# A change to a kernel

A Trainium2 kernel in raw Bass. Each change is traced through the code before it is run; then its result is given, and at the end why.

## The inputs

From the reference program:

~~~python
D_MODEL = 1024
BATCH = 1
SEQ = 512
DEPTH = 2
HEAD_DIM = 64
N_HEADS_A = D_MODEL // (2 * HEAD_DIM)
N_KV_GROUPS = 2
HEADS_PER_GROUP = N_HEADS_A // N_KV_GROUPS
A_WIDTH = N_HEADS_A * HEAD_DIM
KV_WIDTH = N_KV_GROUPS * HEAD_DIM
ROPE_DIM = HEAD_DIM // 4
ROPE_THETA = 500000.0
CMP_BLOCK = 32
CMP_STRIDE = 16
CMP_HIDDEN = 2 * HEAD_DIM
SEL_BLOCK = 64
SEL_TOPK = 16
WINDOW = 512
Q_CHUNK = 128
N_BRANCH = 3
CONV_WIDTH = 3
B_WIDTH = D_MODEL - A_WIDTH
P_IN = A_WIDTH + 6 * KV_WIDTH + N_BRANCH * N_HEADS_A + 3 * B_WIDTH
POOL_WINDOWS = (2, 4, 8, 16)
POOL_GROUP = D_MODEL // len(POOL_WINDOWS)
D_FF = 2816
N_EVEN = (DEPTH + 1) // 2
N_ODD = DEPTH // 2
EPS = 1e-6
NEG = -1e30
kernel_name = 'hybrid_nsa_shortconv_pool_macaron'
_drawn_inputs = setup_inputs
def setup_inputs(seed: int = 0) -> dict:
    key = jax.random.key(seed)
    ks = jax.random.split(key, 20)
    f32 = jnp.float32
    def nrm(k, shape, fan_in):
        return jax.random.normal(k, shape, f32) * (fan_in ** -0.5)
    def gain(k, shape):
        return 1.0 + 0.02 * jax.random.normal(k, shape, f32)
    x = jax.random.normal(ks[0], (BATCH, SEQ, D_MODEL), f32)
    positions = jnp.broadcast_to(jnp.arange(SEQ, dtype=jnp.int32), (BATCH, SEQ))
    return {
        'x': x,
        'positions': positions,
        'ffn_norm': gain(ks[1], (DEPTH, 2, D_MODEL)),
        'ffn_w_gate': nrm(ks[2], (DEPTH, 2, D_MODEL, D_FF), D_MODEL),
        'ffn_w_up': nrm(ks[3], (DEPTH, 2, D_MODEL, D_FF), D_MODEL),
        'ffn_w_down': nrm(ks[4], (DEPTH, 2, D_FF, D_MODEL), D_FF),
        'mix_norm': gain(ks[5], (DEPTH, D_MODEL)),
        'hyb_w_in': nrm(ks[6], (N_EVEN, D_MODEL, P_IN), D_MODEL),
        'hyb_q_norm': gain(ks[7], (N_EVEN, HEAD_DIM)),
        'hyb_k_norm': gain(ks[8], (N_EVEN, N_BRANCH, HEAD_DIM)),
        'hyb_cmp_pos': 0.02 * jax.random.normal(ks[9], (N_EVEN, 2, CMP_BLOCK, HEAD_DIM), f32),
        'hyb_cmp_w1': nrm(ks[10], (N_EVEN, 2, CMP_BLOCK * HEAD_DIM, CMP_HIDDEN), CMP_BLOCK * HEAD_DIM),
        'hyb_cmp_w2': nrm(ks[11], (N_EVEN, 2, CMP_HIDDEN, HEAD_DIM), CMP_HIDDEN),
        'hyb_conv_w': nrm(ks[12], (N_EVEN, CONV_WIDTH, B_WIDTH), CONV_WIDTH),
        'hyb_w_out': nrm(ks[13], (N_EVEN, A_WIDTH + B_WIDTH, D_MODEL), A_WIDTH + B_WIDTH),
        'pool_w': nrm(ks[14], (N_ODD, len(POOL_WINDOWS), POOL_GROUP, POOL_GROUP), POOL_GROUP),
        'pool_scale': 0.5 + 0.05 * jax.random.normal(ks[15], (N_ODD, D_MODEL), f32),
    }
def setup_inputs(seed=0):
    import zlib
    import numpy as np
    out = dict(_drawn_inputs(seed))
    spreads = {}
    factors = {'ffn_norm': 3.444,
     'hyb_q_norm': 8.0,
     'hyb_k_norm': 8.0,
     'hyb_cmp_pos': 8.0,
     'pool_scale': 8.0}
    for name, (base, spread) in spreads.items():
        noise = np.random.default_rng([zlib.crc32(name.encode()), seed]).standard_normal(out[name].shape)
        drawn = base * np.exp(spread * noise) if base else spread * noise
        out[name] = jnp.asarray(drawn.astype(out[name].dtype))
    for name, factor in factors.items():
        out[name] = (out[name] * factor).astype(out[name].dtype)
    return out
~~~

## The kernel

This version passes the check below. Parts that the changes do not touch are left out, as marked.

~~~python
from contextlib import ExitStack
import numpy as np
import concourse.bass as bass
from concourse import mybir
F32 = mybir.dt.float32
F32R = mybir.dt.float32r
BF16 = mybir.dt.bfloat16
I32 = mybir.dt.int32
ALU = mybir.AluOpType
ACT = mybir.ActivationFunctionType
AX_X = mybir.AxisListType.X
P = 128
T = 512
D = 1024
KD = D // P
# ... lines 16 to 18 left out
DH = 64
HEADS = 8
NQ = 4
NC = 31
NCP = 32
EPS = 1e-6
NEG = -1e30
TE = T + 16
# ... lines 27 to 43 left out
for ffn in range(4):
# ... lines 45 to 48 left out
    DMAS[U_LOOP + 4 * u] = 2
for u in range(KD):
    DMAS[U_OUT + u] = 3
def landed_by(n):
    return 16 * sum(DMAS[m] for m in range(n % 4, n + 1, 4))
# ... lines 54 to 59 stand in the diff
AUX = ["gains", "rows", "pos", "rot_ks", "rot_kw", "t_vs", "t_vw", "t_gates", "rot_q0", "rot_q1", "rot_q2", "w2", "rot_kc",
       "t_vc", "rot_q3"]
LAST_P = 24
OUT_AFTER = ((0, 1), (2, 3), (4, 5), (6, 7))
OUT_PARTS = ((0, 2), (2, 4), (4, 6), (6, 7), (7, 8))
R_FFN, R_MIX, R_PSC, R_CONV, R_QN, R_KN, R_POS, N_ROWS = 0, 32, 48, 56, 68, 69, 72, 104
C_ID, C_ONE, C_BLK, C_ROT, C_MASK = 0, 128, 256, 384, 512
C_CMASK = 640
C_FREQ = 768
C_VALID = 769
C_POOL = 770
N_CONST = C_POOL + 64
# ... lines 72 to 108 left out
def build(nc, A, out):
    with ExitStack() as ctx:
        def sb(name, shape, dt=F32, where=ctx):
            return where.enter_context(nc.sbuf_tensor(name, shape, dt))
        def sem(name):
            return ctx.enter_context(nc.semaphore(name))
        consts = sb("consts", [P, N_CONST])
        ident_b = sb("ident_b", [P, P], BF16)
        ones_r = sb("ones_r", [P, P], F32R)
        mask_b = sb("mask_b", [P, P + NQ * NCP], BF16)
        cols = sb("cols", [P, N_ROWS])
        x_t = sb("x_t", [P, KD * T])
        with ExitStack() as before_output:
            xg_hi = sb("xg_hi", [P, KD * T], F32R, before_output)
        out_rows = sb("out_rows", [P, NQ, D])
        xg_lo = sb("xg_lo", [P, KD * T], F32R)
        raw = sb("raw", [P, 4, KH2 * P])
        w_hi = sb("w_hi", [P, 2, KH2 * P], F32R)
        w_lo = sb("w_lo", [P, 2, KH2 * P], F32R)
        with ExitStack() as at_sums:
            ss_parts = sb("ss_parts", [P, 2, T], F32R, at_sums)
        work = sb("work", [P, 2, T])
        scratch = sb("scratch", [P, 4, T])
        work2, sq, ss, ms = (scratch[:, i, :] for i in range(4))
        rstd = sb("rstd", [P, T])
        cos_t = sb("cos_t", [P, TE])
# ... lines 135 to 140 stand in the diff
            rows = sb("rows", [N_ROWS, P], F32, once)
            x_in = sb("x_in", [P, NQ, D], F32, once)
            pos_i = sb("pos_i", [1, T], I32, once)
            pos_f = sb("pos_f", [1, T], F32, once)
        with ExitStack() as ffn_ctx:
            act_hi = sb("act_hi", [P, KF * T], F32R, ffn_ctx)
            act_lo = sb("act_lo", [P, KF * T], F32R, ffn_ctx)
        with ExitStack() as mix_ctx:
            def mb(name, shape, dt=F32):
                return sb(name, shape, dt, mix_ctx)
            qf = mb("qf", [P, NQ * T])
# ... lines 152 to 177 left out
        with ExitStack() as pool_ctx:
            h_pad = sb("h_pad", [P, KD, TE], F32, pool_ctx)
            sums_v = [sb(f"sums_v{i}", [P, 2, TE], F32, pool_ctx) for i in range(2)]
            sums_p = [sb(f"sums_p{i}", [P, 2, TE], F32, pool_ctx) for i in range(2)]
        ps_s = ctx.enter_context(nc.psum_tensor("ps_s", [P, 4, T], F32))
        ps_y = ctx.enter_context(nc.psum_tensor("ps_y", [P, 2, T], F32))
        ps_stat = ctx.enter_context(nc.psum_tensor("ps_stat", [P, T], F32))
        ps_aux = ctx.enter_context(nc.psum_tensor("ps_aux", [P, T], F32))
        raw_landed = [sem(f"raw_landed{i}") for i in range(4)]
        const_landed = sem("const_landed")
# ... lines 188 to 194 stand in the diff
        rows_turned = sem("rows_turned")
        x_turned = sem("x_turned")
        consts_cast = sem("consts_cast")
        x_ready = sem("x_ready")
        xg_hi_ready = sem("xg_hi_ready")
        xg_lo_ready = sem("xg_lo_ready")
        sq_ready = sem("sq_ready")
        ss_step = sem("ss_step")
        ss_hi_ready = sem("ss_hi_ready")
        ss_lo_ready = sem("ss_lo_ready")
        stat_done = sem("stat_done")
        ms_ready = sem("ms_ready")
        root_ready = sem("root_ready")
# ... lines 208 to 210 left out
        a_ready = sem("a_ready")
        act_hi_ready = sem("act_hi_ready")
        act_lo_ready = sem("act_lo_ready")
        aux_done = sem("aux_done")
        aux_free = sem("aux_free")
        pos_ready = sem("pos_ready")
        pool_step = sem("pool_step")
        pos_landed = sem("pos_landed")
# ... lines 219 to 280 left out
        out_stored = sem("out_stored")
        ident = consts[:, C_ID:C_ID + P]
        ones = consts[:, C_ONE:C_ONE + P]
        block_ones = consts[:, C_BLK:C_BLK + P]
        rot = consts[:, C_ROT:C_ROT + P]
# ... lines 286 to 291 stand in the diff
            return STATS.index(name) - STATS.index("ks") + 1
        def turned_parts(slot_):
            if slot_:
                return pt_b[:, 0, :], pt_b[:, 1, :]
            return xg_hi[:, 4 * T:8 * T], xg_lo[:, 4 * T:8 * T]
# ... lines 297 to 300 left out
        def f32(ap):
            return ap.bitcast(F32)
# ... lines 303 to 305 left out
        def window_sum(tt, then, g, buffers):
# ... lines 307 to 312 left out
            then(tt(src[:, :, 16:32], src[:, :, 16:32],
                    consts[:, C_POOL + 16 * g:C_POOL + 16 * g + 16].unsqueeze(1).to_broadcast([P, 2, 16]), ALU.mult))
            return src
        def x_less_z(tt, g):
            x = x_t[:, 2 * g * T:(2 * g + 2) * T].rearrange("p (k t) -> p k t", k=2)
            return tt(x, x, h_pad[:, 2 * g:2 * g + 2, 16:TE], ALU.subtract)
# ... lines 319 to 326 stand in the diff
                    sp.dma_start(dst, src).then_inc(raw_landed[n % 4], 16)
            def slot(n, blocks=KD):
# ... lines 329 to 336 stand in the diff
            def load_down(ffn, i):
                for u in range(4):
# ... lines 339 to 346 stand in the diff
                    load_down(ffn, i)
            load_ffn(0)
            w_in = A["hyb_w_in"][0]
            for u, col in enumerate((COL_KS, COL_KW, COL_KC, COL_VC, COL_VS, COL_VW, COL_G)):
                load(U_MIX + u, 0, (slot(U_MIX + u), blocks_of(w_in[:, col:col + P])))
            for u in range(4):
                w1 = A["hyb_cmp_w1"][0, u // 2][(u % 2) * KD * P:(u % 2 + 1) * KD * P, :]
# ... lines 354 to 375 left out
            for first, end in OUT_PARTS:
                sp.wait_ge(out_copied, end)
                sp.dma_start(out[0, :, first * P:end * P].rearrange("(q p) f -> p q f", p=P),
                             out_rows[:, :, first * P:end * P]).then_inc(out_stored, 16)
            sp.wait_ge(out_stored, 16 * len(OUT_PARTS))
        @block.tensor
        def _(pe):
            mm = nc.tensor.matmul
            def three(bank, hi, lo, x_hi, x_lo, first, last, **kw):
                mm(bank, hi, x_hi, start=first, stop=False, **kw)
                mm(bank, hi, x_lo, start=False, stop=False, **kw)
                return mm(bank, lo, x_hi, start=False, stop=last, **kw)
            def stat(index, weights, source, cols_=T):
# ... lines 389 to 398 stand in the diff
                for place, k in enumerate(order):
                    if midway and place == midway[0]:
                        midway[1]()
                    if version is not None:
                        pe.wait_ge(xg_lo_ready, KD * XG_OF[version] + place + 1)
                    last_mm = three(bank, w_hi[:, n % 2, k * P:(k + 1) * P], w_lo[:, n % 2, k * P:(k + 1) * P],
                                    tile_of(x_hi, k0 + k), tile_of(x_lo, k0 + k),
                                    first and place == 0, last and place == BLOCKS[n] - 1)
                last_mm.then_inc(unit_done, 1)
            def up(ffn, version, i, peeled):
                for u in range(4):
# ... lines 410 to 422 stand in the diff
                    if h == 0:
                        pe.wait_ge(x_ready, KD * version_out + d - 1)
                    pe.wait_ge(act_lo_ready, KF * ffn + (h + 1) * KH2)
                    unit(n, i, ps_y[:, u // 2, :], act_hi, act_lo, k0=h * KH2, first=(h == 0), last=(h == 1))
# ... lines 427 to 429 left out
            def leave(d):
                pe.wait_ge(x_ready, KD * 6 + d + 1)
                at_least(pe, out_copied, d - 3)
                for q in range(NQ):
                    t = nc.tensor.transpose(ps_s[:, d % 4, q * P:(q + 1) * P], x_t[:, d * T + q * P:d * T + (q + 1) * P],
                                            ident)
                t.then_inc(out_turned, 1)
            def run_ffn(ffn, version, version_out):
                up(ffn, version, 0, True)
                with pe.Fori(1, KF // 2) as i:
                    up(ffn, version, i, False)
                with pe.Fori(0, KD // 2 - (ffn == 3)) as i:
# ... lines 442 to 467 stand in the diff
                unit(n, i, ps_y[:, 0, :] if p == LAST_P else ps_s[:, p % 4, :], xg_hi, xg_lo, **kw)
            def aux_start(name, i=0):
                pe.wait_ge(aux_free, AUX.index(name) + i)
            def head_stat(name, tile, i=0):
                pe.wait_ge(head_sq, head_tiles(name) + i)
                pe.wait_ge(ms_ready, STATS.index(name) + i)
                mm(ps_stat[:, :], block_ones, tile, start=True, stop=True).then_inc(stat_done, 1)
            def rotate(name, slot_, i=0):
                aux_start("rot_" + name, i)
                pe.wait_ge(gained, head_tiles(name) + i)
                mm(ps_aux[:, :], rot, work[:, slot_, :], start=True, stop=True).then_inc(aux_done, 1)
            def turn_vt(name, count, rows_):
# ... lines 480 to 484 left out
                t.then_inc(aux_done, 1)
            def compress(c):
# ... lines 487 to 489 left out
                for h in range(2):
                    n = U_W1 + 2 * c + h
                    pe.wait_ge(lo_ready, n + 1)
                    for k in range(KD):
                        at = (h * KD + k) * 2 * NCP
                        b_hi, b_lo = (pt_b[:, c, part + at:part + at + 2 * NCP].unsqueeze(1).to_broadcast([P, 4, 2 * NCP])
                                      for part in (0, 2 * T))
                        last_mm = three(ps_s[:, p % 4, 0:8 * NCP],
# ... lines 498 to 516 left out
            def project_four(b, i, extra=None):
                for u in range(4):
                    project(U_LOOP + 4 * b + u, i, 9 + 4 * b + u,
                            midway=(5, lambda: head_stat("q3" if b else "q0", sq[:, :], i)) if u == 1 else
# ... lines 521 to 533 left out
            for c in range(2):
                pe.wait_ge(hid_lo_ready, c + 1)
                last_mm = three(ps_aux[:, c * 2 * NCP:(c + 1) * 2 * NCP], w2_hi[:, c, :], w2_lo[:, c, :],
# ... lines 537 to 552 left out
            def scores(j, s):
# ... lines 554 to 560 left out
                for br in range(2):
# ... lines 562 to 564 left out
                    last_mm = mm(bank[:, 0:wide], query, k_lo[:, br, g, 0:wide], start=False, stop=True)
# ... lines 566 to 643 left out
            def from_attention(d):
                n = U_OUT + d
                for k in range(4):
                    last_mm = three(ps_s[:, 2 + d % 2, :], w_hi[:, n % 2, k * P:(k + 1) * P],
# ... lines 648 to 661 left out
            banks = [ps_s[:, 0, :], ps_s[:, 1, :], ps_s[:, 2, :], ps_s[:, 3, :], ps_y[:, 0, :], ps_y[:, 1, :],
                     ps_aux[:, :], ps_stat[:, :]]
            for u, g in enumerate(POOL_ORDER):
# ... lines 665 to 671 left out
                for o in range(2):
                    for k in range(2):
                        at = (2 * k + o) * P
                        last_mm = three(banks[2 * u + o], w_hi[:, n % 2, at:at + P], w_lo[:, n % 2, at:at + P],
# ... lines 676 to 681 left out
        def _(act):
            def copy(dst, src):
                return nc.scalar.copy(dst, src)
            def split(n, i=0):
                at_least(act, unit_done, n - 1 + 4 * i)
                act.wait_ge(raw_landed[n % 4], landed_by(n) + 16 * DMAS[n] * i)
                copy(w_hi[:, n % 2, 0:BLOCKS[n] * P], raw[:, n % 4, 0:BLOCKS[n] * P]).then_inc(hi_ready, 1)
            def xg_high(d, gain):
                nc.scalar.activation(tile_of(xg_hi, d), tile_of(x_t, d), ACT.Copy,
                                     scale=cols[:, bass.ds(gain + d, 1)]).then_inc(xg_hi_ready, 1)
            def take_x(version, d, gain, odd=None):
                at_least(act, ss_step, KD * version + d - 1)
                act.wait_ge(x_ready, KD * version + d + 1)
                if gain is not None:
                    xg_high(d, gain)
                nc.scalar.activation(square_of(d % 2 if odd is None else odd), tile_of(x_t, d),
                                     ACT.Square).then_inc(sq_ready, 1)
            def sums_high(version):
                act.wait_ge(ss_step, KD * (version + 1))
                copy(ss_parts[:, 0, :], ss[:, :]).then_inc(ss_hi_ready, 1)
            def root(name, width, cols_=T, i=0):
                index = STATS.index(name) + i
                act.wait_ge(stat_done, index + 1)
                at_least(act, root_ready, index)
                nc.scalar.activation(ms[:, 0:cols_], ps_stat[:, 0:cols_], ACT.Sqrt, scale=1.0 / width,
                                     bias=eps_col[:, :]).then_inc(ms_ready, 1)
            def up(ffn, b, i, first=False):
                for u in range(4):
# ... lines 710 to 715 left out
                    if u % 2 == 0:
                        act.wait_ge(gate_scaled, KF * ffn + f + 1)
                        nc.scalar.activation(work[:, u // 2, :], work[:, u // 2, :], ACT.Silu).then_inc(silu_ready, 1)
                    else:
                        act.wait_ge(a_ready, KF * ffn + f + 1)
                        copy(tile_of(act_hi, f), work[:, u // 2, :]).then_inc(act_hi_ready, 1)
            def down(ffn, version_out, gain, b, i, last=False):
                for u in range(4):
                    d = 2 * (b + i) + u // 2
                    n = U_FFN[ffn] + 2 * KF + 4 * b + u + 2
                    if n < U_END:
# ... lines 727 to 736 stand in the diff
                    up(ffn, 0, i)
                up(ffn, KF // 2 - 1, 0)
                if ffn == 0:
                    rope_tables()
                with act.Fori(0, KD // 2 - 1) as i:
# ... lines 742 to 774 stand in the diff
                nc.scalar.activation(dst, src, ACT.Square).then_inc(head_sq, 1)
            def split_keys(br):
                act.wait_ge(rope_ready, head_tiles("ks") + br)
                for g in range(2):
                    for h in range(2):
                        last = copy(k_hi[h * DH:(h + 1) * DH, br, g, :], work[g * DH:(g + 1) * DH, br, :])
                last.then_inc(k_hi_ready, 1)
            def odd_keys(c):
# ... lines 783 to 785 left out
                copy(e[DH:P, :, 0:T - 1], e[0:DH, :, 1:T]).then_inc(odd_ready, 1)
            def split_values(br):
                act.wait_ge(aux_done, AUX.index("t_vs") + br + 1)
                copy(v_hi[:, br, :], ps_aux[:, :]).then_inc(v_hi_ready, 1)
            def split_blocks(c):
                act.wait_ge(blk_step, 4 * (c + 1))
                copy(pt_b[:, c, 0:2 * T], qf[:, c * 2 * T:(c + 1) * 2 * T]).then_inc(blk_hi_ready, 1)
            def tanh(c):
                act.wait_ge(gelu_in, c + 1)
                nc.scalar.activation(hid[:, 1, c, :], hid[:, 1, c, :], ACT.Tanh, scale=0.7978845608028654).then_inc(gelu_tanh, 1)
            def split_hidden(c):
                act.wait_ge(hid_ready, c + 1)
                copy(hid_hi[:, c, :], hid[:, 0, c, :]).then_inc(hid_hi_ready, 1)
            def kc_square():
                square_in = kcv[:, 0, :]
                act.wait_ge(aux_free, AUX.index("w2") + 1)
# ... lines 802 to 945 left out
            banks = [ps_s[:, 0, :], ps_s[:, 1, :], ps_s[:, 2, :], ps_s[:, 3, :], ps_y[:, 0, :], ps_y[:, 1, :],
                     ps_aux[:, :], ps_stat[:, :]]
            def take_product(u):
                act.wait_ge(unit_done, U_POOL + u + 1)
                for o in range(2):
                    d = 2 * POOL_ORDER[u] + o
                    last = nc.scalar.activation(h_pad[:, d, 16:TE], banks[2 * u + o], ACT.Copy,
                                                scale=cols[:, R_PSC + d:R_PSC + d + 1])
# ... lines 954 to 983 left out
        def _(dve):
            tt = nc.vector.tensor_tensor
            stt = nc.vector.scalar_tensor_tensor
            ts = nc.vector.tensor_scalar
# ... lines 988 to 991 left out
                dve.wait_ge(dve_step, steps[0])
            def split(n, i=0):
                dve.wait_ge(hi_ready, n + 1 + 4 * i)
                size = BLOCKS[n] * P
# ... lines 996 to 1002 stand in the diff
                    at_least(dve, gained, head_tiles(name) - 1 + i)
                dve.wait_ge(ms_ready, STATS.index(name) + i + 1)
                nc.vector.reciprocal(dst, ms[:, 0:cols_]).then_inc(root_ready, 1)
            def xg_low(version, d, gain):
                place = tile_order(2).index(d) if version == 2 else d
                dve.wait_ge(xg_hi_ready, KD * XG_OF[version] + place + 1)
                stt(tile_of(xg_lo, d), tile_of(x_t, d), cols[:, bass.ds(gain + d, 1)], f32(tile_of(xg_hi, d)),
                    ALU.mult, ALU.subtract).then_inc(xg_lo_ready, 1)
            def up(ffn, version, b, i, first=False):
                for u in range(4):
                    n, f = U_FFN[ffn] + 4 * b + u, 2 * (b + i) + u // 2
# ... lines 1014 to 1021 stand in the diff
                        tt(work[:, u // 2, :], ps_s[:, u // 2, :], rstd[:, :], ALU.mult).then_inc(gate_scaled, 1)
                    else:
                        a = work[:, u // 2, :]
                        tt(work2[:, :], ps_s[:, 2 + u // 2, :], rstd[:, :], ALU.mult).then_inc(up_scaled, 1)
                        dve.wait_ge(silu_ready, KF * ffn + f + 1)
                        dve.wait_ge(up_scaled, KF * ffn + f + 1)
                        tt(a, a, work2[:, :], ALU.mult).then_inc(a_ready, 1)
                        dve.wait_ge(act_hi_ready, KF * ffn + f + 1)
                        tt(tile_of(act_lo, f), a, f32(tile_of(act_hi, f)), ALU.subtract).then_inc(act_lo_ready, 1)
            def leave(d):
                dve.wait_ge(out_turned, d + 1)
                nc.vector.tensor_copy(out_rows[:, :, d * P:(d + 1) * P],
                                      ps_s[:, d % 4, :].rearrange("p (q f) -> p q f", q=NQ)).then_inc(out_copied, 1)
            def down(ffn, version_out, gain, b, i):
                for u in range(4):
# ... lines 1037 to 1039 left out
                    if u % 2:
                        dve.wait_ge(unit_done, n + 1 + 4 * i)
                        stt(tile_of(x_t, d), ps_y[:, u // 2, :], 0.5, tile_of(x_t, d), ALU.mult,
                            ALU.add).then_inc(x_ready, 1)
                        if gain is not None:
                            xg_low(version_out, d, gain)
# ... lines 1046 to 1056 stand in the diff
                with dve.Fori(0, KD // 2 - 1) as i:
                    down(ffn, version_out, gain, 0, i)
                down(ffn, version_out, gain, KD // 2 - 1, 0)
            nc.vector.memset(eps_col[:, :], EPS)
# ... lines 1061 to 1082 stand in the diff
                bank = ps_y[:, 0, :] if p == LAST_P else ps_s[:, p % 4, :]
                tt(dst, bank[src_rows, :], rstd[src_rows, :], ALU.mult).then_inc(proj_scaled, 1)
            def gain_and_norm(name, gain, dst, cols_=T, i=0):
                dve.wait_ge(root_ready, STATS.index(name) + 1 + i)
                stt(dst, dst, cols[:, gain:gain + 1], ss[:, 0:cols_], ALU.mult, ALU.mult).then_inc(gained, 1)
            def rope(name, dst, i=0):
                dve.wait_ge(aux_done, AUX.index("rot_" + name) + 1 + i)
                dve.wait_ge(m1_ready, head_tiles(name) + i)
                tt(dst, ps_aux[:, :], sin_t[:, 0:T], ALU.mult).then_inc(aux_free, 1)
                dve.wait_ge(aux_free, AUX.index("rot_" + name) + 1 + i)
                tt(dst, dst, m1[:, :], ALU.add).then_inc(rope_ready, 1)
# ... lines 1094 to 1101 left out
            def values_low(br):
                dve.wait_ge(v_hi_ready, br + 1)
                tt(v_lo[:, br, :], ps_aux[:, :], f32(v_hi[:, br, :]), ALU.subtract).then_inc(aux_free, 1)
            def pairs_of(n, p, c):
                dve.wait_ge(unit_done, n + 1)
# ... lines 1107 to 1301 left out
            def output_low(j, pair):
# ... lines 1303 to 1305 left out
                rows_, at = slice(g * DH, (g + 1) * DH), bass.ds(j * T + c * 2 * P, 2 * P)
# ... lines 1307 to 1363 left out
            def add_mean(g, total):
                for o in range(2):
                    x = tile_of(x_t, 2 * g + o)
                    stt(x, total[:, o, 16:TE], 1.0 / (2 << g), x, ALU.mult, ALU.add).then_inc(x_ready, 1)
# ... lines 1368 to 1373 left out
            dve.wait_ge(root_ready, STATS.index("x4") + 1)
# ... lines 1375 to 1379 left out
            split(U_POOL + 5)
            pool_group(2)
            lows(1)
            dve.wait_ge(less_z, 1)
            add_mean(3, sums_p[1])
# ... lines 1385 to 1391 stand in the diff
        @block.gpsimd
        def _(pool):
            tt = nc.gpsimd.tensor_tensor
            ts = nc.gpsimd.tensor_scalar
            steps = [0]
            def then(ins):
                steps[0] += 1
                ins.then_inc(pool_step, 1)
# ... lines 1400 to 1406 stand in the diff
                    else:
                        pool.wait_ge(ss_step, KD * version + d)
                        tt(ss[:, :], ss[:, :], square_of(d), ALU.add).then_inc(ss_step, 1)
            def cosine(name, slot_, i=0):
                pool.wait_ge(gained, head_tiles(name) + i)
                at_least(pool, rope_ready, head_tiles(name) - 1 + i)
# ... lines 1413 to 1421 stand in the diff
                for part in PI_PARTS:
                    then(ts(step_, turns, part * many, None, ALU.mult))
                    then(tt(ang, ang, step_, ALU.subtract))
            ts(ang, ang, 3.1415925, -3.1415925, ALU.min, ALU.max).then_inc(turn_ready, 1)
            sums(1)
            nc.gpsimd.memset(prob[:, :, :].rearrange("p c (g t) -> p c g t", g=2)[:, :, :, T - 1:TE], 0.0).then_inc(mix_zeroed, 1)
            pool.wait_ge(trig_ready, 3)
            def blocks(c):
# ... lines 1430 to 1433 left out
                for g in range(2):
                    for a in range(2):
                        at = R_POS + 16 * c + 8 * a
                        tt(dst[:, g, 8 * a:8 * a + 8, :], e[:, g, :, a:a + NCP, 0],
                           cols[:, at:at + 8].unsqueeze(2).to_broadcast([P, 8, NCP]), ALU.add).then_inc(blk_step, 1)
            def blocks_low(c):
                pool.wait_ge(blk_step, 4 * (c + 1))
                pool.wait_ge(blk_hi_ready, c + 1)
                tt(pt_b[:, c, 2 * T:4 * T], qf[:, c * 2 * T:(c + 1) * 2 * T], f32(pt_b[:, c, 0:2 * T]),
                   ALU.subtract).then_inc(blk_lo_ready, 1)
# ... lines 1444 to 1497 left out
~~~

## The check

Each version is built for the chip and then run in the instruction-level simulator with its race detector on. The run must end, and the outputs must be finite and agree with the reference within bounds. A version can fail by a data race, a semaphore race, a deadlock, NaN or inf, wrong values, a read of memory that it has not written, or a refusal by the build. The simulator fills memory that was never written with NaN and refuses most reads of bytes that still belong to an earlier tile.

## Change 1, to the kernel above

~~~diff
--- before.py
+++ after.py
@@ -54,6 +54,8 @@
 XG_OF = {version: version for version in range(6)}
 POOL_ORDER = (0, 3, 1, 2)
 LATE = NQ
+COPY_ORDER = (0, 1, 4, 3, 2, 5, 6, 7)
+FIRST_ORDER = (1, 0, 2, 3, 4, 5, 6, 7)
 def tile_order(version):
     return [*range(LATE, KD - 1), *range(LATE), KD - 1] if version == 2 else [*range(KD)]
 STATS = ["x0", "x1", "ks", "kw", "q0", "q1", "q2", "kc", "q3", "x2", "x3", "x4", "x5"]
@@ -135,6 +137,8 @@
         sin_t = sb("sin_t", [P, TE])
         w2_raw = sb("w2_raw", [P, 2, 2, DH])
         half = sb("half", [P, 1])
+        token = sb("token", [P, 80])
+        sums_t, root_t, rstd_t = token[:, 0:8], token[:, 8:12], token[:, 12:16]
         ang, turns, step_ = sin_t[:, 0:T], cos_t[:, 0:T], ss[:, :]
         eps_col = sb("eps_col", [P, 1])
         with ExitStack() as once:
@@ -188,7 +192,11 @@
         gains_landed = sem("gains_landed")
         rows_landed = sem("rows_landed")
         w2_landed = sem("w2_landed")
-        x_landed = [sem(f"x_landed{i}") for i in range(NQ)]
+        x_landed = [sem(f"x_landed{i}") for i in range(2 * NQ)]
+        ident_landed = sem("ident_landed")
+        token_sq = sem("token_sq")
+        token_rstd = sem("token_rstd")
+        diag_ready = sem("diag_ready")
         hi_ready = sem("hi_ready")
         lo_ready = sem("lo_ready")
         unit_done = sem("unit_done")
@@ -286,6 +294,9 @@
         freq = consts[:, C_FREQ:C_FREQ + 1]
         def tile_of(tensor, d):
             return tensor[:, bass.ds(d * T, T)]
+        turned_banks = [ps_y[:, 0, :], ps_y[:, 1, :], ps_stat[:, :], ps_s[:, 3, :], ps_s[:, 1, :], ps_aux[:, :],
+                        ps_y[:, 0, :], ps_y[:, 1, :]]
+        squared_tokens = [work[:, 0, :], work[:, 1, :], *(scratch[:, i, :] for i in range(4)), rstd[:, :], cos_t[:, 0:T]]
         def square_of(d):
             return scratch[:, 1 - d % 2, :]
         def head_tiles(name):
@@ -319,8 +330,10 @@
         block = ctx.enter_context(nc.Block())
         @block.sync
         def _(sp):
-            for q in range(NQ):
-                sp.dma_start(x_in[:, q, :], A["x"][0, q * P:(q + 1) * P, :]).then_inc(x_landed[q], 16)
+            def load_x(h):
+                for q in range(NQ):
+                    sp.dma_start(x_in[:, q, h * T:(h + 1) * T],
+                                 A["x"][0, q * P:(q + 1) * P, h * T:(h + 1) * T]).then_inc(x_landed[NQ * h + q], 16)
             def load(n, i, *parts):
                 at_least(sp, lo_ready, n - 3 + 4 * i)
                 for dst, src in parts:
@@ -329,8 +342,8 @@
                 return raw[:, n % 4, 0:blocks * P].rearrange("p (k f) -> p k f", f=P)
             def blocks_of(w):
                 return w.rearrange("(k p) f -> p k f", p=P)
-            def load_up(ffn, i):
-                for u in range(4):
+            def load_up(ffn, i, units=range(4)):
+                for u in units:
                     n, f = U_FFN[ffn] + u, 2 * i + u // 2
                     w = A["ffn_w_up" if u % 2 else "ffn_w_gate"][ffn // 2, ffn % 2]
                     load(n, i, (slot(n), blocks_of(w[:, bass.ds(f * P, P)])))
@@ -339,8 +352,27 @@
                     n, d, h = U_FFN[ffn] + 2 * KF + u, 2 * i + u // 2, u % 2
                     w = A["ffn_w_down"][ffn // 2, ffn % 2]
                     load(n, i, (slot(n, KH2), blocks_of(w[h * KH2 * P:(h + 1) * KH2 * P, bass.ds(d * P, P)])))
+            def load_vectors():
+                sp.dma_start(consts[:, P:N_CONST], A["consts"][:, P:N_CONST]).then_inc(const_landed, 16)
+                sp.dma_start(rows[R_MIX:R_PSC, :], A["mix_norm"].rearrange("l (k p) -> (l k) p", p=P)).then_inc(rows_landed, 16)
+                sp.dma_start(rows[R_PSC:R_CONV, :], A["pool_scale"].rearrange("l (k p) -> (l k) p", p=P)).then_inc(rows_landed, 16)
+                sp.dma_start(rows[R_CONV:R_QN, :], A["hyb_conv_w"].rearrange("l i (k p) -> (l i k) p", p=P)).then_inc(rows_landed, 16)
+                for g in range(2):
+                    sp.dma_start(rows[R_QN:R_KN, g * DH:(g + 1) * DH], A["hyb_q_norm"]).then_inc(rows_landed, 16)
+                    sp.dma_start(rows[R_KN:R_POS, g * DH:(g + 1) * DH], A["hyb_k_norm"][0]).then_inc(rows_landed, 16)
+                sp.dma_start(rows[R_POS:N_ROWS, :], A["hyb_cmp_pos"].rearrange("l c (j e) d -> (l c j) (e d)", e=2)).then_inc(rows_landed, 16)
+                sp.dma_start(pos_i[:, :], A["positions"]).then_inc(pos_landed, 16)
+                for g in range(2):
+                    sp.dma_start(w2_raw[:, :, g, :], A["hyb_cmp_w2"][0].rearrange("c h d -> h c d")).then_inc(w2_landed, 16)
             def load_ffn(ffn):
-                load_up(ffn, 0)
+                if ffn == 0:
+                    load_x(0)
+                    load_up(0, 0, (0,))
+                    load_x(1)
+                    load_up(0, 0, (1, 2, 3))
+                    load_vectors()
+                else:
+                    load_up(ffn, 0)
                 with sp.Fori(1, KF // 2) as i:
                     load_up(ffn, i)
                 with sp.Fori(0, KD // 2) as i:
@@ -389,10 +421,27 @@
                 at_least(pe, ms_ready, index)
                 mm(ps_stat[:, 0:cols_], weights, source, start=True, stop=True).then_inc(stat_done, 1)
             def total_stat(version):
-                pe.wait_ge(ss_lo_ready, version + 1)
+                pe.wait_ge(ss_lo_ready, version)
                 at_least(pe, ms_ready, STATS.index(f"x{version}"))
                 mm(ps_stat[:, :], ones_r[:, :], ss_parts[:, 0, :], start=True, stop=False)
                 mm(ps_stat[:, :], ones_r[:, :], ss_parts[:, 1, :], start=False, stop=True).then_inc(stat_done, 1)
+            def first_unit():
+                for place, k in enumerate(FIRST_ORDER):
+                    if place == 2:
+                        turn_x(NQ - 1, range(4, KD - 1))
+                        for q in range(NQ):
+                            turn_x(q, (KD - 1,))
+                    hi, lo = (w[:, 0, k * P:(k + 1) * P] for w in (w_hi, w_lo))
+                    pe.wait_ge(xg_hi_ready, place + 1)
+                    if place == 0:
+                        pe.wait_ge(hi_ready, 1)
+                    mm(ps_s[:, 0, :], hi, tile_of(xg_hi, k), start=place == 0, stop=False)
+                    pe.wait_ge(xg_lo_ready, place + 1)
+                    mm(ps_s[:, 0, :], hi, tile_of(xg_lo, k), start=False, stop=False)
+                    if place == 0:
+                        pe.wait_ge(lo_ready, 1)
+                    last_mm = mm(ps_s[:, 0, :], lo, tile_of(xg_hi, k), start=False, stop=place == KD - 1)
+                last_mm.then_inc(unit_done, 1)
             def unit(n, i, bank, x_hi, x_lo, k0=0, first=True, last=True, version=None, midway=None):
                 pe.wait_ge(lo_ready, n + 1 + 4 * i)
                 order = range(BLOCKS[n]) if version is None else tile_order(version)
@@ -410,13 +459,32 @@
                     n, f = U_FFN[ffn] + u, 2 * i + u // 2
                     at_least(pe, up_scaled if u % 2 else gate_scaled, KF * ffn + f - 1)
                     fresh = peeled and u == 0
+                    if peeled and version == 0:
+                        if u == 0:
+                            first_unit()
+                            continue
+                        if u >= 2:
+                            pe.wait_ge(x_ready, COPY_ORDER.index(4 if u == 2 else 3) + 1)
                     unit(n, i, ps_s[:, (u % 2) * 2 + u // 2, :], xg_hi, xg_lo, version=version if fresh else None,
-                         midway=(4, lambda: total_stat(version)) if peeled and u == 1 else None)
-                    if fresh:
-                        if version == 0:
+                         midway=(4, lambda: total_stat(version)) if peeled and u == 1 and version else None)
+                    if peeled and version == 0:
+                        if u == 2:
+                            spread_rstd()
+                            turn_rows()
+                        if u == 3:
                             pe.wait_ge(aux_free, AUX.index("pos"))
                             pe.wait_ge(pos_ready, 1)
                             mm(ps_aux[:, :], ones[0:1, :], pos_f[0:1, :], start=True, stop=True).then_inc(aux_done, 1)
+            def spread_rstd():
+                pe.wait_ge(const_landed, 16)
+                pe.wait_ge(diag_ready, 1)
+                for q in range(NQ):
+                    last_mm = mm(ps_stat[:, q * P:(q + 1) * P], ones, work2[:, q * P:(q + 1) * P], start=True, stop=True)
+                last_mm.then_inc(stat_done, 1)
+            def turn_rows():
+                pe.wait_ge(rows_landed, 16 * 8)
+                pe.wait_ge(x_ready, COPY_ORDER.index(5) + 1)
+                nc.tensor.transpose(ps_aux[:, 0:N_ROWS], rows[:, :], ident[0:N_ROWS, 0:N_ROWS]).then_inc(aux_done, 1)
             def down(ffn, version_out, i, leaving=False):
                 for u in range(4):
                     n, d, h = U_FFN[ffn] + 2 * KF + u, 2 * i + u // 2, u % 2
@@ -442,26 +510,23 @@
                     down(ffn, version_out, i)
                 if ffn == 3:
                     down(ffn, version_out, KD // 2 - 1, leaving=True)
-            pe.wait_ge(const_landed, 16)
+            pe.wait_ge(ident_landed, 16)
             pe.wait_ge(gains_landed, 16)
             nc.tensor.transpose(ps_aux[:, 0:R_MIX], rows[0:R_MIX, :], ident[0:R_MIX, 0:R_MIX]).then_inc(aux_done, 1)
-            banks = [ps_s[:, 0, :], ps_s[:, 1, :], ps_s[:, 2, :], ps_s[:, 3, :], ps_y[:, 0, :], ps_y[:, 1, :],
-                     ps_stat[:, :], ps_s[:, 1, :]]
-            def turn_x(d, q):
-                return nc.tensor.transpose(banks[d][:, q * P:(q + 1) * P], x_in[:, q, d * P:(d + 1) * P], ident)
-            for q in range(NQ):
-                pe.wait_ge(x_landed[q], 16)
-                for d in range(KD - 1):
-                    turned = turn_x(d, q)
+            def turn_x(q, tiles):
+                pe.wait_ge(x_landed[NQ * (tiles[0] // 4) + q], 16)
+                for d in tiles:
+                    if d == 5 and q == 0:
+                        pe.wait_ge(aux_free, 1)
+                    if d >= 6 and q == 0:
+                        pe.wait_ge(x_ready, COPY_ORDER.index(d - 6) + 1)
+                    turned = nc.tensor.transpose(turned_banks[d][:, q * P:(q + 1) * P], x_in[:, q, d * P:(d + 1) * P], ident)
                     if q == NQ - 1:
                         turned.then_inc(x_turned, 1)
-            pe.wait_ge(x_ready, 2)
             for q in range(NQ):
-                turned = turn_x(KD - 1, q)
-            turned.then_inc(x_turned, 1)
-            pe.wait_ge(rows_landed, 16 * 8)
-            pe.wait_ge(aux_free, 1)
-            nc.tensor.transpose(ps_aux[:, 0:N_ROWS], rows[:, :], ident[0:N_ROWS, 0:N_ROWS]).then_inc(aux_done, 1)
+                turn_x(q, range(4))
+            for q in range(NQ - 1):
+                turn_x(q, range(4, KD - 1))
             run_ffn(0, 0, 1)
             def project(n, i, p, **kw):
                 at_least(pe, proj_scaled, p - 3 + 4 * i)
@@ -727,10 +792,31 @@
                         split(n, i)
                     if u % 2 and version_out < 6:
                         take_x(version_out, d, gain, u // 2)
+            def square_tokens(h, q):
+                act.wait_ge(x_landed[NQ * h + q], 16)
+                at = NQ * h + q
+                nc.scalar.activation(squared_tokens[at], x_in[:, q, h * T:(h + 1) * T], ACT.Square,
+                                     accum_out=sums_t[:, at:at + 1]).then_inc(token_sq, 1)
+            def first_high(d):
+                if d == 0:
+                    act.wait_ge(x_ready, 1)
+                else:
+                    act.wait_ge(x_turned, d + 1)
+                nc.scalar.activation(tile_of(xg_hi, d), turned_banks[d] if d else tile_of(x_t, 0), ACT.Copy,
+                                     scale=cols[:, R_FFN + d:R_FFN + d + 1]).then_inc(xg_hi_ready, 1)
+            def first_root():
+                for q in range(1, NQ):
+                    square_tokens(1, q)
+                act.wait_ge(ss_step, KD)
+                nc.scalar.activation(root_t, root_t, ACT.Sqrt, scale=1.0 / D, bias=eps_col[:, :]).then_inc(ms_ready, 1)
             def run_ffn(ffn, version, version_out, gain):
-                sums_high(version)
+                if version:
+                    sums_high(version)
                 split(U_FFN[ffn] + 2)
-                root(f"x{version}", D)
+                if version:
+                    root(f"x{version}", D)
+                else:
+                    first_root()
                 nc.scalar.preload_act_table(ACT.Silu)
                 up(ffn, 0, 0, first=True)
                 with act.Fori(1, KF // 2 - 1) as i:
@@ -742,33 +828,31 @@
                     down(ffn, version_out, gain, 0, i)
                 down(ffn, version_out, gain, KD // 2 - 1, 0)
             def rope_tables():
+                act.wait_ge(const_landed, 16)
+                copy(ones_r[:, :], ones)
+                copy(ident_b[:, :], ident).then_inc(consts_cast, 1)
+                copy(mask_b[:, :], consts[:, C_MASK:C_CMASK + NQ * NCP]).then_inc(consts_cast, 1)
                 act.wait_ge(turn_ready, 1)
                 nc.scalar.activation(turns, ang, ACT.Abs).then_inc(trig_ready, 1)
                 nc.scalar.activation(sin_t[:, 0:T], ang, ACT.Sin).then_inc(trig_ready, 1)
                 act.wait_ge(trig_ready, 2)
                 nc.scalar.activation(cos_t[:, 0:T], turns, ACT.Sin, scale=-1.0,
                                      bias=half[:, :]).then_inc(trig_ready, 1)
+            act.dma_start(consts[:, 0:P], A["consts"][:, 0:P]).then_inc(ident_landed, 16)
             act.dma_start(rows[R_FFN:R_MIX, :], A["ffn_norm"].rearrange("l h (k p) -> (l h k) p", p=P)).then_inc(gains_landed, 16)
-            act.dma_start(consts[:, :], A["consts"]).then_inc(const_landed, 16)
-            act.dma_start(rows[R_MIX:R_PSC, :], A["mix_norm"].rearrange("l (k p) -> (l k) p", p=P)).then_inc(rows_landed, 16)
-            act.dma_start(rows[R_PSC:R_CONV, :], A["pool_scale"].rearrange("l (k p) -> (l k) p", p=P)).then_inc(rows_landed, 16)
-            act.dma_start(rows[R_CONV:R_QN, :], A["hyb_conv_w"].rearrange("l i (k p) -> (l i k) p", p=P)).then_inc(rows_landed, 16)
-            for g in range(2):
-                act.dma_start(rows[R_QN:R_KN, g * DH:(g + 1) * DH], A["hyb_q_norm"]).then_inc(rows_landed, 16)
-                act.dma_start(rows[R_KN:R_POS, g * DH:(g + 1) * DH], A["hyb_k_norm"][0]).then_inc(rows_landed, 16)
-            act.dma_start(rows[R_POS:N_ROWS, :], A["hyb_cmp_pos"].rearrange("l c (j e) d -> (l c j) (e d)", e=2)).then_inc(rows_landed, 16)
-            act.dma_start(pos_i[:, :], A["positions"]).then_inc(pos_landed, 16)
-            for g in range(2):
-                act.dma_start(w2_raw[:, :, g, :], A["hyb_cmp_w2"][0].rearrange("c h d -> h c d")).then_inc(w2_landed, 16)
-            act.wait_ge(const_landed, 16)
-            copy(ones_r[:, :], ones)
+            for q in range(NQ - 1):
+                square_tokens(0, q)
             act.wait_ge(aux_free, 1)
-            for d in range(KD):
-                take_x(0, d, R_FFN)
-                if d in (0, 2):
-                    split(d // 2)
-            copy(ident_b[:, :], ident).then_inc(consts_cast, 1)
-            copy(mask_b[:, :], consts[:, C_MASK:C_CMASK + NQ * NCP]).then_inc(consts_cast, 1)
+            first_high(1)
+            first_high(0)
+            split(0)
+            first_high(2)
+            first_high(3)
+            square_tokens(0, NQ - 1)
+            square_tokens(1, 0)
+            for d in range(4, KD):
+                first_high(d)
+            split(1)
             run_ffn(0, 0, 1, R_MIX)
             def square(name, dst, src, i=0):
                 act.wait_ge(stat_done, STATS.index(name) + i)
@@ -996,7 +1080,7 @@
                 tt(w_lo[:, n % 2, 0:size], raw[:, n % 4, 0:size], f32(w_hi[:, n % 2, 0:size]),
                    ALU.subtract).then_inc(lo_ready, 1)
             def sums_low(version):
-                dve.wait_ge(ss_hi_ready, version + 1)
+                dve.wait_ge(ss_hi_ready, version)
                 tt(ss_parts[:, 1, :], ss[:, :], f32(ss_parts[:, 0, :]), ALU.subtract).then_inc(ss_lo_ready, 1)
             def invert(name, dst, cols_=T, i=0):
                 if name[0] != "x":
@@ -1014,8 +1098,13 @@
                     if first and u < 2:
                         if u == 0:
                             split(n + 3)
+                            if version == 0:
+                                dve.wait_ge(stat_done, 1)
+                                nc.vector.tensor_copy(rstd[:, :], ps_stat[:, :]).then_inc(root_ready, 1)
                     else:
                         split(n + 2, i)
+                        if first and u == 2 and version == 0:
+                            positions()
                     dve.wait_ge(unit_done, n + 1 + 4 * i)
                     dve.wait_ge(root_ready, STATS.index(f"x{version}") + 1)
                     if u % 2 == 0:
@@ -1046,11 +1135,42 @@
                     if version_out == 6 and b:
                         for o in OUT_AFTER[u]:
                             leave(o)
+            def copy_x(d):
+                dve.wait_ge(x_turned, d + 1)
+                nc.vector.tensor_copy(tile_of(x_t, d), turned_banks[d]).then_inc(x_ready, 1)
+            def first_low(d):
+                dve.wait_ge(xg_hi_ready, FIRST_ORDER.index(d) + 1)
+                stt(tile_of(xg_lo, d), turned_banks[d] if d else tile_of(x_t, 0), cols[:, R_FFN + d:R_FFN + d + 1], f32(tile_of(xg_hi, d)),
+                    ALU.mult, ALU.subtract).then_inc(xg_lo_ready, 1)
+            def first_rstd():
+                for d in COPY_ORDER[2:]:
+                    copy_x(d)
+                dve.wait_ge(token_sq, 2 * NQ)
+                tt(root_t, sums_t[:, 0:NQ], sums_t[:, NQ:2 * NQ], ALU.add).then_inc(ss_step, KD)
+                dve.wait_ge(pos_landed, 16)
+                nc.vector.tensor_copy(pos_f[:, :], pos_i[:, :]).then_inc(pos_ready, 1)
+                dve.wait_ge(ms_ready, 1)
+                nc.vector.reciprocal(rstd_t, root_t).then_inc(token_rstd, 1)
+                dve.wait_ge(token_rstd, 1)
+                for q in range(NQ):
+                    last = ts(work2[:, q * P:(q + 1) * P], ident, rstd_t[:, q:q + 1], None, ALU.mult)
+                last.then_inc(diag_ready, 1)
+            def positions():
+                dve.wait_ge(aux_done, AUX.index("rows") + 1)
+                nc.vector.tensor_copy(cols[:, R_MIX:N_ROWS], ps_aux[:, R_MIX:N_ROWS]).then_inc(aux_free, 1)
             def run_ffn(ffn, version, version_out, gain):
-                sums_low(version)
+                if version:
+                    sums_low(version)
                 split(U_FFN[ffn] + 2)
-                invert(f"x{version}", rstd[:, :])
+                if version:
+                    invert(f"x{version}", rstd[:, :])
+                else:
+                    first_rstd()
                 up(ffn, version, 0, 0, first=True)
+                if version == 0:
+                    dve.wait_ge(const_landed, 16)
+                    dve.wait_ge(aux_done, AUX.index("pos") + 1)
+                    ts(ang, ps_aux[:, :], freq, None, ALU.mult).then_inc(aux_free, 1)
                 with dve.Fori(1, KF // 2 - 1) as i:
                     up(ffn, version, 0, i)
                 up(ffn, version, KF // 2 - 1, 0)
@@ -1061,22 +1181,15 @@
             then(nc.vector.memset(half[:, :], float(np.pi / 2)))
             dve.wait_ge(aux_done, 1)
             nc.vector.tensor_copy(cols[:, 0:R_MIX], ps_aux[:, 0:R_MIX]).then_inc(aux_free, 1)
-            banks = [ps_s[:, 0, :], ps_s[:, 1, :], ps_s[:, 2, :], ps_s[:, 3, :], ps_y[:, 0, :], ps_y[:, 1, :],
-                     ps_stat[:, :], ps_s[:, 1, :]]
-            for d in range(KD):
-                dve.wait_ge(x_turned, d + 1)
-                nc.vector.tensor_copy(tile_of(x_t, d), banks[d]).then_inc(x_ready, 1)
-                if d:
-                    xg_low(0, d - 1, R_FFN)
-                if d in (1, 3):
-                    split(d // 2)
-            xg_low(0, KD - 1, R_FFN)
-            dve.wait_ge(pos_landed, 16)
-            nc.vector.tensor_copy(pos_f[:, :], pos_i[:, :]).then_inc(pos_ready, 1)
-            dve.wait_ge(aux_done, AUX.index("rows") + 1)
-            nc.vector.tensor_copy(cols[:, R_MIX:N_ROWS], ps_aux[:, R_MIX:N_ROWS]).then_inc(aux_free, 1)
-            dve.wait_ge(aux_done, AUX.index("pos") + 1)
-            ts(ang, ps_aux[:, :], freq, None, ALU.mult).then_inc(aux_free, 1)
+            copy_x(0)
+            first_low(1)
+            first_low(0)
+            split(0)
+            first_low(2)
+            copy_x(1)
+            for d in range(3, KD):
+                first_low(d)
+            split(1)
             run_ffn(0, 0, 1, R_MIX)
             def scaled(n, p, dst, src_rows=slice(0, P), i=0):
                 dve.wait_ge(unit_done, n + 1 + 4 * i)
@@ -1385,7 +1498,7 @@
             lows(2)
             lows(3)
             for d in range(KD // 2, KD):
-                dve.wait_ge(sq_ready, KD * 5 + d + 1)
+                dve.wait_ge(sq_ready, KD * 4 + d + 1)
                 dve.wait_ge(ss_step, KD * 5 + d)
                 tt(ss[:, :], ss[:, :], square_of(d), ALU.add).then_inc(ss_step, 1)
             run_ffn(3, 5, 6, None)
@@ -1400,7 +1513,7 @@
                 pool.wait_ge(pool_step, steps[0])
             def sums(version, tiles=KD):
                 for d in range(tiles):
-                    pool.wait_ge(sq_ready, KD * version + d + 1)
+                    pool.wait_ge(sq_ready, KD * (version - 1) + d + 1)
                     if d == 0:
                         at_least(pool, stat_done, STATS.index(f"x{version}"))
                         nc.gpsimd.tensor_copy(ss[:, :], square_of(d)).then_inc(ss_step, 1)
@@ -1413,9 +1526,7 @@
                 tt(m1[:, :], work[:, slot_, :], cos_t[:, 0:T], ALU.mult).then_inc(m1_ready, 1)
             nc.gpsimd.memset(sin_t[:, T:TE], 0.0)
             then(nc.gpsimd.memset(cos_t[:, T:TE], 0.0))
-            sums(0)
             pool.wait_ge(aux_free, AUX.index("pos") + 1)
-            pool.wait_ge(stat_done, 1)
             for many in (1024.0, 1.0):
                 then(ts(turns, ang, 1.0 / (2 * np.pi * many), ROUND, ALU.mult, ALU.add))
                 then(ts(turns, turns, ROUND, None, ALU.subtract))
~~~

### Trace

1. The diff in order.
   - COPY_ORDER and FIRST_ORDER are added.
   - `token` [128, 80] holds sums_t, root_t and rstd_t.
   - x_landed grows to 8; ident_landed, token_sq, token_rstd and diag_ready are new.
   - turned_banks and squared_tokens are new views.
   - SP: x is loaded in halves, and most of the constants and row vectors move from ACT's queue to SP.
   - PE: first_unit, spread_rstd and turn_rows are new; the rows transpose moves into the first `up`, after unit 2; total_stat waits one lower.
   - ACT: square_tokens, first_high and first_root replace take_x(0); the casts move to rope_tables.
   - DVE: copy_x, first_low, first_rstd and positions are new; rows and positions move into run_ffn.
   - sq_ready bases drop by 8, and Pool's sums(0) goes.

2. Counters. Version 0 no longer raises sq_ready, so `KD * (version - 1) + d + 1` and DVE's `KD * 4 + d + 1` for version 5 match. ss_step still gains 8 through `.then_inc(ss_step, KD)`, so version 1 starts at 8. ss_hi_ready and ss_lo_ready lose one each, matching the waits at `version`. For x0, ms_ready, stat_done and root_ready each still gain one. aux_done keeps gains, rows, pos = 1, 2, 3, and aux_free the same.

3. Do the eight transposed tiles collide in PSUM? The banks are y0, y1, stat, s3, s1, aux, y0, y1. Tile 6 reuses y0 after x_ready 1, which is copy_x(0); first_high(0) and first_low(0) read x_t rather than the bank. Tile 7 reuses y1 after x_ready 2, which is copy_x(1), queued behind first_low(1), which waited for first_high(1). Unit 2 writes s1 after x_ready 3 (tile 4 copied), unit 3 writes s3 after x_ready 4. spread_rstd writes ps_stat after diag_ready, behind all copies. turn_rows writes ps_aux after x_ready 6, tile 5's copy. The Trainium skill says even two reads of one bank by ScalarE and VectorE collide; here, for d from 1 to 7, DVE's read of tile d follows xg_hi_ready for d, so ACT's read is over, and for tile 0 ACT reads x_t rather than the bank. Closed.

4. Can the start deadlock? PE turns tiles 0–3, then the first three quarters of tiles 4–6, needing aux_free 1 and x_ready 1. DVE gives both without later PE work. first_unit place 0 takes k=1: first_high(1) needs x_turned 2, and split(0) follows first_high(0). At place 2 PE finishes tiles 4–6, then tile 7 after x_ready 2; DVE reaches copy_x(1) through first_low(2), which needs only x_turned 3. Places 2 to 7 follow ACT's order 2..7. Unit 1 needs lo_ready 2, from split(1) at the end of the start. Unit 2 needs lo_ready 3, and split(2) needs unit_done 1. DVE then copies the tiles, waits token_sq 8, and raises ss_step; ACT, after its last three squares, takes the root; DVE writes the diagonals; PE spreads. Unit 3 needs split(3), which needs unit_done 2. No cycle appears.

5. Arithmetic and scratch. Token squares sum each half row, sums_t columns q and 4+q are added, Sqrt with 1/D gives the root, and the reciprocal is placed on four diagonals in work2. ones times a diagonal block gives rstd at each column on every partition. Squares go to work, scratch, rstd and cos_t, all rewritten only after token_sq 8. DVE's work2 write in `up` u=1 comes after stat_done 1, so the spread has read its diagonals. Same-engine reads have waits: token_rstd before rstd_t is read, root_ready before rstd is read.

6. Constants. `ones` is read by PE after const_landed, freq by DVE after const_landed, and ident reaches ACT and DVE through PE's ident_landed wait and aux_done. ones_r is cast in rope_tables, before ACT's sums_high(1), which orders total_stat(1). Closed.

7. The moved readers of the `once` tensors need their storage checked. `once` holds rows, x_in, pos_i and pos_f and closes before `act_hi` and `act_lo` are allocated in ffn_ctx. The language releases a tensor on leaving its context, so act_hi starts where rows started. Per partition: rows takes bytes 0–511, x_in 512–16895, pos_i 16896–18943, pos_f 18944–20991. act_hi tile f takes 2048f to 2048f+2047. Tile 0 therefore covers all of rows.

8. x_in and pos_f under this layout. The squares are before token_sq 8, and the transposes before unit_done 1; both precede any a_ready. pos_f lies under tiles 9 and 10. DVE waits aux_done 3 after the first `up`, before producing later tiles, so the position matmul has read pos_f. Both close.

9. rows: is turn_rows' read finished before ACT writes act_hi tile 0? PE's order is unit 0, unit 1, unit 2, `spread_rstd()`, `turn_rows()`, unit 3. The spread raises stat_done to 1; the transpose that reads rows on 104 partitions comes next and raises aux_done to 2.

10. The writer's chain: DVE at u=0 does split(3) and waits stat_done 1, copies rstd, then waits unit_done 1 and raises gate_scaled. At u=1 it takes neither a split nor positions(), because `if first and u < 2` holds; it waits unit_done 2, root_ready 1, silu_ready 1 and up_scaled 1, then raises a_ready to 1. ACT at u=1 runs `act.wait_ge(a_ready, KF * ffn + f + 1)` with f=0, then `copy(tile_of(act_hi, f), ...)` into bytes 0–2047. The head of ACT's `up` is left out; its split(3) would need only unit_done 2 from PE.

11. The only wait on the rows transpose is `dve.wait_ge(aux_done, AUX.index("rows") + 1)` in positions(), called at `u == 2`, after DVE's a_ready and its act_hi_ready wait for tile 0. The latest PE events known to ACT before its write are the spread and unit 1. turn_rows sits after both, and may additionally be held by `rows_landed` at 128, whose DMAs are now issued late on SP. Those DMAs also write rows, and nothing before ACT's write waits for them either. Previously the transpose stood before unit 0 on PE, so unit_done 1 covered it. That cover is gone.

12. Forecast. The bank reuse and the new statistics path are ordered. The fault is act_hi tile 0 written by ACT over rows while PE's transpose, and even the row DMAs, are unordered with it. Timing may often put the transpose first, but no semaphore does, on every schedule. A race report between the act_hi write and the accesses to rows is expected first. The reservation is that the overlay rests on the allocator reusing the released space from its start.

Verdict before the run: it fails with a data race (chance of passing: 14 in 100).

### Result

The version failed with a data race.

~~~text
RaceCondition: Single-core race (core 0)
WRITE(act_hi) without proper synchronization with prior op READ(rows) which is PE instruction #110, but this WRITE is only synchronized with PE instructions through #109.
Prior Instruction I-724 :  PE Matmult wait:S[x_ready]>=6 out=[dt.float32@ps_aux_set:[[512, 128], [1, 104]]] in=[dt.float32@consts_set:[[834, 104], [1, 104]], dt.float32@rows_set:[[128, 104], [1, 128]]] start_tensor_calc=True stop_tensor_calc=True is_transpose=True tile_size=(128, 128) tile_position=(0, 0)  update:S[aux_done]++1
Current Instruction I-4174 : ACT TensorCopy wait:S[a_ready]>=1 out=[dt.float32r@act_hi_set:[[11264, 128], [1, 512]]] in=[dt.float32@work_set:[[1024, 128], [1, 512]]]  update:S[act_hi_ready]++1
~~~

## Trying a fix

Steps 9 to 11 found this fault: PE instruction #110 is the rows transpose, and ACT's act_hi write after `a_ready` 1 is covered only through #109, the last spread matmul. Swapping the two calls puts the transpose, with its `rows_landed` wait, under `stat_done` 1.

~~~diff
--- before.py
+++ after.py
@@ -470,6 +470,6 @@
                     if peeled and version == 0:
                         if u == 2:
+                            turn_rows()
                             spread_rstd()
-                            turn_rows()
                         if u == 3:
                             pe.wait_ge(aux_free, AUX.index("pos"))
~~~

DVE waits `stat_done` 1 before it raises `a_ready`, so ACT's tile 0 write then follows the transpose and the eight row DMAs. No count changes. The transpose needs only the SP loads and `x_ready` 6, which DVE raises before it waits for the root, so no cycle arises. `ps_aux` and `ps_stat` are different banks. The remaining risk is a second fault in the large change, perhaps in left-out lines. Chance of passing: 84 in 100.

The patched version passed the check.

The pass confirms that the swapped calls order the `rows` transpose before ACT's write; the patched version was not run on a chip. It cures the fault by ordering. It gives up an overlap: the rstd spread now also waits behind `rows_landed` and the transpose, so the first gate product does too. The code shows another place: a wait for `aux_done` 2 on DVE or ACT before the first `act_hi` copy.

## Why change 1 failed

Bytes that a closed context releases may be written by the next tensor only after the last reads of the old one's data still in them. That follows from the overlay in step 7; the Trainium skill's overview also says that engines run independently and that unsynchronised access to one memory is a real hazard. Before the change the transpose preceded unit 0 on PE, so `unit_done` 1 covered it. If the last of the row DMAs landed only after ACT's write, rows already in place would be overwritten before the transpose read them, and a late DMA would overwrite part of `act_hi` tile 0; this was not run on a chip.

The trace in hindsight. Steps 7 and 9 to 11 decided the case, and they hold. The doubt of step 12, whether the allocator reuses the released space from its start, is met by the message, which reports `act_hi` and `rows` as overlapping. Step 10 rested in part on the left-out head of ACT's `up`; the message confirms that no wait there covers the transpose. The row DMAs of step 11 were not reported against the same write; the patched version orders them as well, since PE waits for `rows_landed` before the transpose and the spread. The closings of steps 3 to 6 and of step 8 agree with its pass.

To carry over. When a change moves the last read of a tensor from a closed context to a later place, compute which tiles of the next context lie on its bytes, and check that the first write to each is ordered, directly or through other engines, after the moved read and after the DMAs that fill the old tensor.
